# A change to a kernel

A Trainium2 kernel in Tile for eight cores. Each change is traced through the code before it is run; then its result is given, and at the end why.

## The inputs

From the reference program:

~~~python
D_MODEL = 1024
BATCH = 1
SEQ = 128
DEPTH = 2
DEC_BATCH = 1
DEC_SEQ = 512
PAST_LEN = 128
GRID_W = 64
N_MIXERS = 2
N_MLA = (DEPTH + 1) // 2
N_CONV = DEPTH // 2
N_HEADS = 8
Q_LORA = 512
KV_LORA = 256
QK_NOPE = 128
QK_ROPE = 64
QK_DIM = QK_NOPE + QK_ROPE
V_DIM = 128
ROPE_THETA = 10000.0
CONV_WIDTH = 31
CONV_PAD = (CONV_WIDTH - 1) // 2
D_FF = ((8 * D_MODEL // 3 + 255) // 256) * 256
Q_BLOCK = 128
EPS = 1e-6
kernel_name = "hybrid_mla_conformer_diffusion_step"
_drawn_inputs = setup_float32
def setup_float32(seed: int = 0) -> dict:
    key = jax.random.key(0)
    ks = iter(jax.random.split(key, 64))
    f32 = jnp.float32
    def w(shape, fan_in, mult=1.0):
        return jax.random.normal(next(ks), shape, f32) * (mult * fan_in ** -0.5)
    def gain(shape):
        return 1.0 + 0.02 * jax.random.normal(next(ks), shape, f32)
    def bias(shape):
        return 0.01 * jax.random.normal(next(ks), shape, f32)
    D = D_MODEL
    return {
        "x_prompt": jax.random.normal(next(ks), (BATCH, SEQ, D), f32),
        "x_sample": jax.random.normal(next(ks), (DEC_BATCH, DEC_SEQ, D), f32),
        "cache_ckv": jax.random.normal(next(ks), (DEC_BATCH, N_MLA, PAST_LEN, KV_LORA), f32),
        "cache_kpe": jax.random.normal(next(ks), (DEC_BATCH, N_MLA, PAST_LEN, QK_ROPE), f32),
        "c": jax.random.normal(next(ks), (DEC_BATCH, D), f32),
        "c_ctx": jax.random.normal(next(ks), (D,), f32),
        "w_mod": w((DEPTH, D, 6 * D), D, 0.5),
        "b_mod": bias((DEPTH, 6 * D)),
        "norm_mix": gain((DEPTH, D)),
        "norm_ffn": gain((DEPTH, D)),
        "mla_w_dq": w((N_MLA, D, Q_LORA), D),
        "mla_q_norm": gain((N_MLA, Q_LORA)),
        "mla_w_uq": w((N_MLA, Q_LORA, N_HEADS * QK_DIM), Q_LORA),
        "mla_w_dkv": w((N_MLA, D, KV_LORA + QK_ROPE), D),
        "mla_kv_norm": gain((N_MLA, KV_LORA)),
        "mla_w_ukv": w((N_MLA, KV_LORA, N_HEADS * (QK_NOPE + V_DIM)), KV_LORA),
        "mla_q_hnorm": gain((N_MLA, QK_DIM)),
        "mla_k_hnorm": gain((N_MLA, QK_DIM)),
        "mla_w_o": w((N_MLA, N_HEADS * V_DIM, D), N_HEADS * V_DIM),
        "conv_w_pw1": w((N_CONV, D, 2 * D), D),
        "conv_b_pw1": bias((N_CONV, 2 * D)),
        "conv_w_dw": w((N_CONV, CONV_WIDTH, D), CONV_WIDTH),
        "conv_b_dw": bias((N_CONV, D)),
        "conv_ln_g": gain((N_CONV, D)),
        "conv_ln_b": bias((N_CONV, D)),
        "conv_w_pw2": w((N_CONV, D, D), D),
        "conv_b_pw2": bias((N_CONV, D)),
        "ffn_w_gate": w((DEPTH, D, D_FF), D),
        "ffn_w_up": w((DEPTH, D, D_FF), D),
        "ffn_w_down": w((DEPTH, D_FF, D), D_FF),
    }
def setup_float32(seed=0):
    import zlib
    import numpy as np
    out = dict(_drawn_inputs(seed))
    spreads = {}
    factors = {'cache_ckv': 6.065,
     'cache_kpe': 8.0,
     'b_mod': 4.171,
     'norm_mix': 2.968,
     'norm_ffn': 6.611,
     'mla_q_norm': 8.0,
     'mla_kv_norm': 2.949,
     'mla_q_hnorm': 8.0,
     'mla_k_hnorm': 8.0,
     'conv_b_pw1': 64.0,
     'conv_b_dw': 52.423,
     'conv_ln_g': 64.0,
     'conv_ln_b': 64.0,
     'conv_b_pw2': 64.0}
    for name, (base, spread) in spreads.items():
        noise = np.random.default_rng([zlib.crc32(name.encode()), seed]).standard_normal(out[name].shape)
        drawn = base * np.exp(spread * noise) if base else spread * noise
        out[name] = __import__('jax').numpy.asarray(drawn.astype(out[name].dtype))
    for name, factor in factors.items():
        out[name] = (out[name] * factor).astype(out[name].dtype)
    return out
def setup_inputs():
    return {k: jnp.asarray(v).astype(jnp.bfloat16) for k, v in setup_float32(0).items()}
~~~

## The kernel

This version passes the check below. Parts that the changes do not touch are left out, as marked.

~~~python
import numpy as np
from concourse import mybir, bass
from concourse.masks import make_identity
BF = mybir.dt.bfloat16
F32 = mybir.dt.float32
F16 = mybir.dt.float16
AF = mybir.ActivationFunctionType
ALU = mybir.AluOpType
AX = mybir.AxisListType
EPS = 1e-6
OFF_B = 0
OFF_C = 13312
MT = [(0, 128), (128, 256), (256, 352)]
C8 = ("core_a", "core_b", "hbm")
def input_shard_spec():
    return {
        "x_prompt": (None, C8, None),
        "x_sample": (None, C8, None),
        "c": (None, C8),
        "c_ctx": (C8,),
        "w_mod": (None, C8, None),
        "norm_mix": (None, C8),
# ... lines 23 to 61 left out
CH = [(0, 128), (128, 384), (384, 640)]
CV = [(0, 128), (128, 368), (368, 640)]
def token_tiles(c0, c1):
    return [(p, min(p + 128, c1)) for p in range(c0, c1, 128)]
def cond_of(c0):
    return 0 if c0 == 0 else 1
def kernel(tc, ins, outs):
# ... lines 69 to 74 left out
    pid = nc.sync.partition_id()
    pidg = nc.gpsimd.partition_id()
    from contextlib import ExitStack
    with ExitStack() as es:
        P = es.enter_context(tc.sbuf_pool(name="main", bufs=1))
        V = es.enter_context(tc.sbuf_pool(name="overlay", bufs=1))
        W2 = es.enter_context(tc.sbuf_pool(name="work", bufs=2))
        PS = es.enter_context(tc.psum_pool(name="ps", bufs=1))
        def wide():
            return PS.tile([128, 1024], F32, name="wide", tag="wide", bufs=2)
        def mid(dt=F32):
            return PS.tile([128, 512 if dt == F32 else 1024], dt, name="mid", tag="mid", bufs=2)
        def small():
            return PS.tile([128, 512], F32, name="small", tag="small", bufs=2)
        def after(dma, inst):
            tc.add_manual_dep(
                dma.ins, inst.ins.name,
                mybir.DependencyInfo(mybir.DependencyClass.Sync, mybir.DependencyReason.DATA),
                reason="load issued after this point")
        x0r = P.tile([128, 8, 80], BF, name="x0r")
        m0r = P.tile([128, 8, 33], F32, name="m0r")
        mar = P.tile([128, 8, 48], F32, name="mar")
        mor = P.tile([128, 8, 14], F32, name="mor")
        EB = P.tile([128, 5120], F16, name="EB")
        EKS = EB[:, 0:1536].rearrange("p (t f) -> p t f", t=3)
        EKP = EB[:, 1536:1920].rearrange("p (t f) -> p t f", t=3)
        EQ = EB[:, 1920:4480].rearrange("p (t f) -> p t f", t=4)
        FIN = P.tile([128, 5, 1024], BF, name="FIN")
        O = P.tile([128, 8, 640], BF, name="O")
        Y = [P.tile([128, 8, 642], BF, name=f"Y{i}") for i in range(2)]
        Y.append(Y[0])
        Z = O
        AC = P.tile([128, 3, 8, 640], BF, name="AC")
        STR = [P.tile([128, 8, 3], F32, name=f"STR{i}") for i in range(9)]
        STL = [P.tile([128, 8, 6], F32, name=f"STL{i}") for i in range(3)]
        shared = [x0r, m0r, mar, mor, EB, FIN, O, Y[0], Y[1], AC, *STR, *STL]
        cc = es.enter_context(
            tc.collective(replica_groups=rg, shared_outs=[t[:] for t in shared], sems=64)
        )
        semi = iter(cc.sems)
        es.enter_context(tc.manual_schedule())
        def send(dst, src, **kw):
            s = next(semi)
            inc = cc.remote_dma_broadcast_einops(dst, src, remote_sem=s, **kw)
            cc.wait_inc(s, inc, acquire=[dst])
        AG = dict(repeat="R p f -> S p R f")
        A2A = dict(rearrange="R p S f -> S p R f")
        EG = dict(repeat="R p t f -> S p t (R f)")
        wm = AC[:].rearrange("p m r f -> p (m r f)")[:, 0:12288].rearrange("p (l f) -> p l f", l=2)
        wm0 = P.tile([128, 2048], BF, name="wm0")
        xt = V.tile([80, 1024], BF, name="xt", offset=OFF_C)
        cf = P.tile([128, 2], BF, name="cf")
        rowsA = P.tile([128, 128], BF, name="rowsA")
        rowsK = P.tile([32, 128], BF, name="rowsK")
        rowsQ = P.tile([32, 128], BF, name="rowsQ")
        rowsC = P.tile([48, 128], BF, name="rowsC")
        fill = P.tile([128, 512], BF, name="fill")
# ... lines 132 to 144 left out
        wdq = V.tile([128, 8, 512], BF, name="wdq", offset=OFF_B)
        wdkv = V.tile([128, 8, 320], BF, name="wdkv", offset=OFF_B + 8192)
# ... lines 147 to 149 left out
        ident = P.tile([128, 128], BF, name="ident")
        make_identity(nc, ident[:])
        nc.gpsimd.dma_start(out=rowsA[96:98, :], in_=ins["norm_mix"][:, :])
        nc.gpsimd.dma_start(out=rowsK[4:6, :], in_=ins["mla_kv_norm"].rearrange("o (a f) -> (o a) f", f=128))
        nc.gpsimd.dma_start(out=rowsK[6:10, :], in_=ins["mla_q_norm"].rearrange("o (a f) -> (o a) f", f=128))
        nc.gpsimd.dma_start(out=rowsK[1:2, :], in_=ins["mla_k_hnorm"][:, 0:128])
        nc.gpsimd.dma_start(out=rowsK[3:4, 0:64], in_=ins["mla_k_hnorm"][:, 128:192])
        identh = P.tile([128, 128], F16, name="identh")
        ones = fill[:, 0:128]
        mean1 = P.tile([128, 1], BF, name="mean1")
        nc.vector.memset(mean1[:], 1.0 / 1024)
        mhalf = P.tile([128, 16], F32, name="mhalf")
        part = {}
        for key in ((0, 128), (0, 368), (1, 128), (1, 368)):
            part[key] = P.tile([128, 6], F32, name=f"part{key[0]}_{key[1]}")
            nc.gpsimd.memset(part[key][:], 1.0)
        nc.vector.memset(mhalf[:], -0.5)
        epsc = P.tile([128, 2], F32, name="epsc")
        nc.vector.memset(epsc[:, 0:1], EPS)
        nc.vector.memset(epsc[:, 1:2], float(-0.5 * np.log(192.0)))
        fb = [P.tile([128, 6, 2], F32, name=f"fb{l}") for l in range(2)]
        ek = P.tile([128, 3, 80], F16, name="ek")
        nc.vector.memset(ek[64:128, 2, :], 0.0)
        gp = P.tile([128, 158], BF, name="gp")
        gs = P.tile([128, 542], BF, name="gs")
        for t, n in ((gp, 158), (gs, 542)):
            nc.vector.memset(t[:, 0:15], 0.0)
# ... lines 177 to 180 left out
        def warm(n, tile=None):
            ps = tile if tile is not None else small()
            for _ in range(n):
                nc.tensor.matmul(ps[:, 0:512], lhsT=ones, rhs=fill[:], start=True, stop=True)
        def powhalf(out, in_):
            p, n = out.shape[0], out.shape[1]
            nc.gpsimd.tensor_tensor(out=out, in0=in_, in1=mhalf[:p, :n], op=ALU.pow)
        def act_rsqrt(out, in_, scale, tmp, bias=None):
            p = out.shape[0]
            nc.scalar.activation(tmp, in_, AF.Ln, bias=epsc[:p, 0:1], scale=scale)
            nc.scalar.activation(out, tmp, AF.Exp, scale=-0.5, **({"bias": bias} if bias is not None else {}))
        nb_c = P.tile([128, 2], F32, name="nb_c")
        nc.vector.tensor_scalar(out=nb_c[:], in0=cf[:], scalar1=-1.0, scalar2=80.0, op0=ALU.mult, op1=ALU.min)
        nc.scalar.activation(nb_c[:], nb_c[:], AF.Exp)
        nc.vector.tensor_scalar(out=nb_c[:], in0=nb_c[:], scalar1=1.0, scalar2=None, op0=ALU.add)
        nc.vector.reciprocal(nb_c[:], nb_c[:])
        scb = P.tile([128, 2], F16, name="scb")
        nc.vector.tensor_tensor(out=scb[:], in0=nb_c[:], in1=cf[:], op=ALU.mult)
        ssx = P.tile([128, 1], F32, name="ssx")
        rsx = P.tile([128, 1], F32, name="rsx")
        ltmp = P.tile([128, 5], F32, name="ltmp")
        junk = V.tile([128, 1024], BF, name="junk", offset=OFF_C + 4096)
        nc.scalar.activation(junk[:80, :], xt[:], AF.Square, accum_out=ssx[:80])
        act_rsqrt(rsx[:80], ssx[:80], 1.0 / 1024, ltmp[:80, 0:1])
        warm(9)
        rpa = mid(BF)
        nc.tensor.transpose(rpa[:, 0:128], rowsA[:], ident[:])
        colA = P.tile([128, 4], F32, name="colA")
        bm8 = P.tile([128, 96], F32, name="bm8")
        m0s = P.tile([128, 33], F32, name="m0s")
# ... lines 211 to 214 left out
        for b in range(16):
            nc.tensor.matmul(mps[:, 2 * b:2 * b + 2], lhsT=wm0[:, b * 128:(b + 1) * 128], rhs=scb[:], start=True, stop=True)
        warm(3, mid())
        m0_ready = nc.vector.tensor_tensor(
            out=m0s[:, 0:32].rearrange("p (b c) -> p b c", c=2),
            in0=mps[:, 0:32].rearrange("p (b c) -> p b c", c=2),
            in1=bm8[:, 0:16].unsqueeze(2).broadcast_to([128, 16, 2]), op=ALU.add)
        send(m0r[:], m0s[:], **AG)
        xn = V.tile([80, 1024], F16, name="xn", offset=OFF_C + 2048)
        nc.vector.tensor_scalar(out=xn[:], in0=xt[:], scalar1=rsx[:80], scalar2=None, op0=ALU.mult)
        xnp = mid(F16)
        for k in range(8):
            nc.tensor.transpose(xnp[:, k * 80:(k + 1) * 80], xn[:, k * 128:(k + 1) * 128], identh[:80, :80])
        xnT = V.tile([128, 8, 80], F16, name="xnT", offset=OFF_C + 11648)
# ... lines 229 to 231 left out
        colK = P.tile([128, 32], F32, name="colK")
# ... lines 233 to 237 left out
        kcs = P.tile([64, 1024], F16, name="kcs")
        nc.sync.dma_start(out=kcs[:], in_=kcs_d[:])
        dr = P.tile([64, 256], F16, name="dr")
        nc.sync.dma_start(out=dr[:], in_=dr_d[:])
        ukv = P.tile([128, 2, 256], BF, name="ukv")
        nc.sync.dma_start(out=ukv[:], in_=ins["mla_w_ukv"][0].rearrange("(k p) f -> p k f", p=128))
        cch = P.tile([128, 320], BF, name="cch")
        nc.sync.dma_start(out=cch[:, 0:256], in_=ins["cache_ckv"][0, 0])
        nc.sync.dma_start(out=cch[:, 256:320], in_=ins["cache_kpe"][0, 0])
        uqw = P.tile([128, 4, 192], BF, name="uqw")
        tab = P.tile([128, 640], F16, name="tab")
        M0 = P.tile([128, 16, 2], F32, name="M0")
        nc.vector.tensor_reduce(out=M0[:].rearrange("p b c -> p (b c)"), in_=m0r[:, :, 0:32].rearrange("p r b -> p b r"), op=ALU.add, axis=AX.X)
        G0 = P.tile([128, 8, 2], F32, name="G0")
        nc.vector.scalar_tensor_tensor(out=G0[:], in0=M0[:, 8:16, :], scalar=1.0, in1=m0r[:, :, 32:33].broadcast_to([128, 8, 2]), op0=ALU.add, op1=ALU.mult)
        hx = V.tile([128, 8, 80], F32, name="hx", offset=OFF_C + 6144)
        hh = V.tile([128, 8, 80], F16, name="hh", offset=OFF_C + 8704)
        for c, a, b, eng, k1 in ((1, 16, 80, nc.vector, 5), (0, 0, 16, nc.gpsimd, 8)):
            eng.tensor_tensor(out=hx[:, 0:k1, a:b], in0=xnT[:, 0:k1, a:b], in1=G0[:, 0:k1, c:c + 1].broadcast_to([128, k1, b - a]), op=ALU.mult)
            eng.tensor_tensor(out=hh[:, 0:k1, a:b], in0=hx[:, 0:k1, a:b], in1=M0[:, 0:k1, c:c + 1].broadcast_to([128, k1, b - a]), op=ALU.add)
        for k in range(5, 8):
            nc.scalar.activation(hh[:, k, 16:80], xnT[:, k, 16:80], AF.Identity, scale=G0[:, k, 1:2], bias=M0[:, k, 1:2])
        xps = mid(BF)
        for k in range(8):
            nc.tensor.transpose(xps[:, k * 80:(k + 1) * 80], xt[:, k * 128:(k + 1) * 128], ident[:80, :80])
        xsend = P.tile([128, 8, 80], BF, name="xsend")
        nc.vector.tensor_copy(colK[:], rpk[:, 0:32])
        nc.vector.tensor_copy(xsend[:], xps[:, 0:640].rearrange("p (s f) -> p s f", s=8))
        def compress(ps, w, nt, t0, t1):
            for t in range(t0, t1):
                a, b = nt[t]
                for k in range(8):
                    nc.tensor.matmul(ps[:b - a, t * 80:(t + 1) * 80], lhsT=w[:, k, a:b], rhs=hh[:, k, :], start=k == 0, stop=k == 7)
        def token_sum(sq, nt, ps):
            for t in range(nt):
                nc.tensor.matmul(ps, lhsT=ones, rhs=sq[:, t * 80:(t + 1) * 80], start=t == 0, stop=t == nt - 1)
        kvp = wide()
        compress(kvp, wdkv, [(0, 128), (128, 256), (256, 320)], 0, 3)
        kng, khp = colK[:, 1:2], colK[:64, 3:4]
        QT = [(0, 128), (128, 256), (256, 384), (384, 512)]
        sqkv = V.tile([128, 160], F16, name="sqkv", offset=OFF_C + 9984)
        nc.scalar.activation(sqkv[:], kvp[:, 0:160], AF.Square, scale=1.0 / 16)
        pe_ready = nc.scalar.activation(ek[:64, 2, :], kvp[:64, 160:240], AF.Copy)
        send(EKS[:64, 2:3], ek[:64, 2:3, 16:80], **EG)
        send(EKP[:64, 2:3], ek[:64, 2:3, 0:16], **EG)
        qps = wide()
        compress(qps, wdq, QT, 0, 1)
        token_sum(sqkv, 2, kvp[:, 512:592])
        compress(qps, wdq, QT, 1, 4)
        rsk = P.tile([128, 80], F32, name="rsk")
        act_rsqrt(rsk[:], kvp[:, 512:592], 1.0, rsk[:])
        for t in range(2):
            ek_ready = nc.vector.scalar_tensor_tensor(out=ek[:, t, :], in0=kvp[:, t * 80:(t + 1) * 80], scalar=colK[:, 4 + t:5 + t], in1=rsk[:], op0=ALU.mult, op1=ALU.mult)
        send(EKS[:, 0:2], ek[:, 0:2, 16:80], **EG)
        send(EKP[:, 0:2], ek[:, 0:2, 0:16], **EG)
        colQ = P.tile([128, 32], F32, name="colQ")
        kpg = P.tile([64, 1024], F16, name="kpg")
        nc.vector.tensor_scalar(out=kpg[:], in0=kcs[:], scalar1=khp, scalar2=None, op0=ALU.mult)
        cps = mid(BF)
        nc.tensor.transpose(cps[:, 0:128], cch[:, 0:128], ident[:])
        nc.tensor.transpose(cps[:, 128:256], cch[:, 128:256], ident[:])
        nc.tensor.transpose(cps[:64, 256:384], cch[:, 256:320], ident[:])
        ccT = P.tile([128, 2, 128], BF, name="ccT")
        kpc = P.tile([64, 128], F16, name="kpc")
        csg = P.tile([128, 640], F16, name="csg")
        def load_wm(l, a, b, gate=None):
            for x in range(a, b, 1024):
                d = nc.sync.dma_start(out=wm[:, l, x:x + 1024], in_=ins["w_mod"][l, :, x:x + 1024])
                if gate is not None and x == a:
                    after(d, gate)
        wow = P.tile([128, 8, 128], BF, name="wow")
        wgu = [P.tile([128, 8, 704], BF, name="wgu0"), None]
        wd = [P.tile([128, 3, 8, 128], BF, name=f"wd{l}") for l in range(2)]
        def pieces_gu(l):
            g = ins["ffn_w_gate"][l].rearrange("(k p) f -> p k f", p=128)
            u = ins["ffn_w_up"][l].rearrange("(k p) f -> p k f", p=128)
            return [(wgu[l][:, k:k + 4, o:o + 352], w[:, k:k + 4, :]) for k in (0, 4) for o, w in ((0, g), (352, u))]
        def pieces_d(l):
            v = ins["ffn_w_down"][l].rearrange("(r q) f -> q r f", q=352)
            return [(wd[l][:b - a, m], v[a:b]) for m, (a, b) in enumerate(MT)]
        def load(pieces, gates=()):
            for n, (o, i) in enumerate(pieces):
                d = nc.sync.dma_start(out=o, in_=i)
                if n < len(gates):
                    after(d, gates[n])
        d = nc.sync.dma_start(out=uqw[:], in_=ins["mla_w_uq"][0].rearrange("(k p) f -> p k f", p=128))
        after(d, pe_ready)
        nc.sync.dma_start(out=tab[:], in_=cs_d[:])
        nc.sync.dma_start(out=rowsQ[0:1, :], in_=ins["mla_q_hnorm"][:, 0:128])
        nc.sync.dma_start(out=rowsQ[1:2, 0:64], in_=ins["mla_q_hnorm"][:, 128:192])
        qh4 = ins["mla_q_hnorm"][:, 128:192].rearrange("o (a b c) -> o a b c", a=2, b=2)
        rw4 = rowsQ[1:2, 64:128].rearrange("o (a b c) -> o a b c", a=2, b=2)
        nc.sync.dma_start(out=rw4[:, :, 0, :], in_=qh4[:, :, 1, :])
        nc.sync.dma_start(out=rw4[:, :, 1, :], in_=qh4[:, :, 0, :])
        nc.sync.dma_start(out=rowsQ[2:4, :], in_=ins["norm_ffn"][:, :])
        load_wm(0, 2048, 4096, gate=ek_ready)
        B_ = [OFF_B]
        C_ = [OFF_C]
        def ov(which, shape, dt, name):
            n = int(np.prod(shape[1:])) * (4 if dt == F32 else 2)
            t = V.tile(shape, dt, name=name, offset=which[0])
            which[0] += (n + 31) // 32 * 32
            return t
        kcos = ov(B_, [64, 768], F16, "kcos")
        ksin = ov(B_, [64, 512], F16, "ksin")
        sqkp = ov(B_, [64, 768], F16, "sqkp")
        sqk = ov(B_, [128, 768], F16, "sqk")
        rkb = ov(C_, [128, 768], F32, "rkb")
        knh = ov(C_, [128, 768], F16, "knh")
        vv = ov(C_, [128, 6, 128], BF, "vv")
        k2h = ov(C_, [128, 768], F16, "k2h")
        eq = P.tile([128, 4, 80], F16, name="eq")
        KP = [(256, 768), (0, 256)]
        sqq = V.tile([128, 320], F16, name="sqq", offset=OFF_C + 10304)
        nc.scalar.activation(sqq[:], qps[:, 0:320], AF.Square, scale=1.0 / 16)
        nc.scalar.activation(sqkp[:, 256:768], EKS[:64, 2, :], AF.Square, scale=1.0 / 16)
        token_sum(sqq, 4, qps[:, 512:592])
        nc.vector.tensor_tensor(out=kcos[:, 256:768], in0=EKS[:64, 2, :], in1=kpg[:, 0:512], op=ALU.mult)
        nc.vector.tensor_tensor(out=ksin[:], in0=EKS[:64, 2, :], in1=kpg[:, 512:1024], op=ALU.mult)
        rsq_ = P.tile([128, 80], F32, name="rsq")
        act_rsqrt(rsq_[:], qps[:, 512:592], 0.5, rsq_[:])
        nc.scalar.activation(ccT[:], cps[:, 0:256].rearrange("p (k f) -> p k f", k=2), AF.Copy)
        nc.scalar.activation(kpc[:], cps[:64, 256:384], AF.Copy)
        eq_ready = nc.vector.tensor_tensor(out=eq[:], in0=qps[:, 0:320].rearrange("p (t f) -> p t f", t=4), in1=rsq_[:].unsqueeze(1).broadcast_to([128, 4, 80]), op=ALU.mult)
        send(EQ, eq[:], **EG)
        nc.scalar.activation(sqkp[:, 128:256], kpc[:], AF.Square, scale=1.0 / 16)
        nc.scalar.activation(sqkp[:, 0:128], EKP[:64, 2, :], AF.Square, scale=1.0 / 16)
        nc.vector.tensor_scalar(out=kcos[:, 128:256], in0=kpc[:], scalar1=khp, scalar2=None, op0=ALU.mult)
        nc.vector.tensor_scalar(out=kcos[:, 0:128], in0=EKP[:64, 2, :], scalar1=khp, scalar2=None, op0=ALU.mult)
        load_wm(0, 4096, 6144, gate=eq_ready)
        load_wm(1, 0, 6144)
        nc.sync.dma_start(out=wow[:], in_=ins["mla_w_o"][0].rearrange("(k p) f -> p k f", p=128))
        skb = [mid(), small()]
        kd = [mid(), small()]
        kn = wide()
        for k in range(2):
            nc.tensor.matmul(kn[:, 512:1024], lhsT=ukv[:, k, 0:128], rhs=EKS[:, k, :], start=k == 0, stop=k == 1)
        for a, r in ((256, EKP[:, 0:2]), (384, ccT[:])):
            for k in range(2):
                nc.tensor.matmul(kn[:, a:a + 128], lhsT=ukv[:, k, 0:128], rhs=r[:, k, :], start=k == 0, stop=k == 1)
        for i, (a, b) in enumerate(KP):
            nc.scalar.activation(sqk[:, a:b], kn[:, 256 + a:256 + b], AF.Square, scale=1.0 / 16)
            nc.tensor.matmul(skb[i][:, 0:b - a], lhsT=ones[:64, :], rhs=sqkp[:, a:b], start=True, stop=False)
            if i == 0:
                nc.tensor.matmul(kd[0][:], lhsT=dr[:, 0:128], rhs=kcos[:, 256:768], start=True, stop=False)
                nc.tensor.matmul(kd[0][:], lhsT=dr[:, 128:256], rhs=ksin[:], start=False, stop=True)
            else:
                nc.tensor.matmul(kd[1][:, 0:256], lhsT=dr[:, 0:128], rhs=kcos[:, 0:256], start=True, stop=True)
            nc.tensor.matmul(skb[i][:, 0:b - a], lhsT=ones, rhs=sqk[:, a:b], start=False, stop=True)
        kpc_g = ov(C_, [128, 256], F32, "kpc_g")
        nc.scalar.activation(kpc_g[:], kn[:, 256:512], AF.Copy, scale=kng)
        for i, (a, b) in enumerate(KP):
            act_rsqrt(rkb[:, a:b], skb[i][:, 0:b - a], 256.0 / 192, rkb[:, a:b])
        nc.tensor.matmul(kn[:, 0:32], lhsT=rowsQ[:], rhs=ident[:32, :32], start=True, stop=True)
        uqf = P.tile([128, 4, 256], F16, name="uqf")
        for k in range(4):
# ... lines 394 to 396 left out
        for a in range(2):
            nc.vector.tensor_scalar(out=rov[:, :, a, 0, :], in0=pev[:, :, a, 1, :], scalar1=-1.0, scalar2=None, op0=ALU.mult)
            nc.vector.tensor_copy(rov[:, :, a, 1, :], pev[:, :, a, 0, :])
        nc.vector.tensor_copy(colQ[:], kn[:, 0:32])
        nc.vector.tensor_copy(colA[:, 2:4], colQ[:, 2:4])
        nc.vector.tensor_scalar(out=csg[:], in0=tab[:], scalar1=colQ[:, 1:2], scalar2=None, op0=ALU.mult)
        for i, (a, b) in enumerate(KP):
            nc.vector.tensor_tensor(out=k2h[:, a:b], in0=kd[i][:, 0:b - a], in1=rkb[:, a:b], op=ALU.mult)
            if i == 0:
                nc.vector.scalar_tensor_tensor(out=knh[:, a:b], in0=kn[:, 256 + a:256 + b], scalar=kng, in1=rkb[:, a:b], op0=ALU.mult, op1=ALU.mult)
            else:
                nc.gpsimd.tensor_tensor(out=knh[:, a:b], in0=kpc_g[:], in1=rkb[:, a:b], op=ALU.mult)
        EQv = EQ.rearrange("p t (r f) -> p t r f", f=80)
        QP = [(512, 16, 80, 128), (128, 0, 16, 0)]
        qw = wide()
        qp = [qw[:, 512:1024], qw[:, 384:512]]
        qn, vps = [mid(), small()], [mid(), small()]
        for ps, w0 in ((qp, 128), (qn, 0)):
            for i, (n, x, y, _) in enumerate(QP):
                for k in range(4):
                    nc.tensor.matmul(ps[i][:, 0:n], lhsT=uqf[:, k, w0:w0 + 128], rhs=EQv[:, k, :, x:y], start=k == 0, stop=k == 3)
        send(x0r[:], xsend[:], **A2A)
        for t in range(6):
            if t == 0:
                lh = EKP
            elif t == 1:
                lh = ccT
# ... lines 424 to 426 left out
            for k in range(2):
                nc.tensor.matmul(o, lhsT=lh[:, k, :], rhs=ukv[:, k, 128:256], start=k == 0, stop=k == 1)
        sqn = ov(B_, [128, 640], F16, "sqn")
        sqp = ov(B_, [64, 640], F16, "sqp")
        qng = ov(B_, [128, 640], F16, "qng")
        q2 = ov(B_, [128, 640], F16, "q2")
        for i, (n, _, _, o) in enumerate(QP):
            nc.scalar.activation(sqp[:, o:o + n], qp[i][:64, 0:n], AF.Square, scale=1.0 / 16)
            nc.vector.tensor_tensor(out=q2[:, o:o + n], in0=qp[i][:, 0:n], in1=csg[:, o:o + n], op=ALU.mult)
        for i, (n, _, _, o) in enumerate(QP):
            nc.scalar.activation(sqn[:, o:o + n], qn[i][:, 0:n], AF.Square, scale=1.0 / 16)
        nc.vector.tensor_scalar(out=qng[:, 128:640], in0=qn[0][:], scalar1=colQ[:, 0:1], scalar2=None, op0=ALU.mult)
        nc.scalar.activation(qng[:, 0:128], qn[1][:, 0:128], AF.Copy, scale=colQ[:, 0:1])
        warm(2, wide())
        nc.vector.tensor_copy(vv[:, 2:6], vps[0][:].rearrange("p (t f) -> p t f", t=4))
        nc.vector.tensor_copy(vv[:, 0:2], vps[1][:, 0:256].rearrange("p (t f) -> p t f", t=2))
        stq = small()
        rqc = P.tile([128, 5], F32, name="rqc")
        rqn = P.tile([128, 5], F32, name="rqn")
        def query_rstd(t0, t1):
            for t in range(t0, t1):
                nc.tensor.matmul(stq[:, t:t + 1], lhsT=sqn[:, t * 128:(t + 1) * 128], rhs=ones[:, 0:1], start=True, stop=False)
                nc.tensor.matmul(stq[:, t:t + 1], lhsT=sqp[:, t * 128:(t + 1) * 128], rhs=ones[:64, 0:1], start=False, stop=True)
            act_rsqrt(rqc[:, t0:t1], stq[:, t0:t1], 256.0 / 192, ltmp[:, t0:t1], bias=epsc[:, 1:2])
            return nc.vector.tensor_scalar(out=rqn[:, t0:t1], in0=rqc[:, t0:t1], scalar1=-1.0, scalar2=None, op0=ALU.mult)
        r_q = query_rstd(0, 2)
        nc.gpsimd.dma_start(out=rowsC[0:31, :], in_=ins["conv_w_dw"][0])
        nc.gpsimd.dma_start(out=rowsC[32:33, :], in_=ins["conv_ln_g"][:, :])
        nc.gpsimd.dma_start(out=rowsC[33:34, :], in_=ins["conv_ln_b"][:, :])
        nc.gpsimd.dma_start(out=rowsC[34:35, :], in_=ins["conv_b_dw"][:, :])
        nc.gpsimd.dma_start(out=rowsC[35:36, :], in_=ins["conv_b_pw1"][:, bass.ds(pidg * 128, 128)])
        nc.gpsimd.dma_start(out=rowsC[36:37, :], in_=ins["conv_b_pw1"][:, bass.ds(pidg * 128 + 1024, 128)])
        bp2 = P.tile([1, 128], BF, name="bp2")
        nc.gpsimd.dma_start(out=bp2[:], in_=ins["conv_b_pw2"][:, :])
        osend = P.tile([128, 640], BF, name="osend")
        def scores(i):
            qs = slice(i * 128, (i + 1) * 128)
            s = mid() if i == 0 else wide()
            if i == 0:
                parts, lo, hi, kts = [(0, 128, 0)], 0, 128, [0]
            else:
                parts, lo, hi, kts = [(512, 512, 256), (384, 128, 128)], 384, 1024, [1, 2, 3, 4, 5]
            for off, n, kc in parts:
                nc.tensor.matmul(s[:, off:off + n], lhsT=qng[:, qs], rhs=knh[:, kc:kc + n], start=True, stop=False)
                nc.tensor.matmul(s[:, off:off + n], lhsT=q2[:, qs], rhs=k2h[:, kc:kc + n], start=False, stop=True)
            return [i, qs, s[:, lo:hi], None, hi - lo, kts]
        def rowmax(h):
            i, s = h[0], h[2]
            mx = W2.tile([128, 1], F32, name="mx")
            nc.vector.tensor_reduce(out=mx[:], in_=s, op=ALU.max, axis=AX.X)
            nb = W2.tile([128, 1], F32, name="nb")
            nc.vector.tensor_tensor(out=nb[:], in0=mx[:], in1=rqn[:, i:i + 1], op=ALU.mult)
            h[3] = nb
        def expo(h):
            i, qs, s, nb, nk, kts = h
            pe_ = W2.tile([128, 640], BF, name="pe_")
            rsum = W2.tile([128, 1], F32, name="rsum")
            r = nc.scalar.activation(pe_[:, 0:nk], s, AF.Exp, bias=nb[:], scale=rqc[:, i:i + 1], accum_out=rsum[:])
            h[2:4] = [pe_, rsum]
            return r
        def soft(h):
            i, qs, pe_, rsum, nk, kts = h
            rinv = W2.tile([128, 1], F32, name="rinv")
            nc.vector.reciprocal(rinv[:], rsum[:])
            nc.vector.tensor_scalar(out=pe_[:, 0:nk], in0=pe_[:, 0:nk], scalar1=rinv[:], scalar2=None, op0=ALU.mult)
        def turn(h):
            i, qs, pe_, rsum, nk, kts = h
            tp = mid(BF)
            for n in range(len(kts)):
                nc.tensor.transpose(tp[:, n * 128:(n + 1) * 128], pe_[:, n * 128:(n + 1) * 128], ident[:])
            h.append(tp)
        def turn_copy(h):
            nk, tp = h[4], h[6]
            pT = W2.tile([128, 640], BF, name="pT")
            r = nc.scalar.activation(pT[:, 0:nk], tp[:, 0:nk], AF.Copy)
            h.append(pT)
            return r
        def values(h):
            i, qs, kts, pT = h[0], h[1], h[5], h[7]
            op = small()
            for n, kt in enumerate(kts):
                nc.tensor.matmul(op[:, 0:128], lhsT=vv[:, kt, :], rhs=pT[:, n * 128:(n + 1) * 128], start=n == 0, stop=n == len(kts) - 1)
            nc.vector.tensor_copy(osend[:, qs], op[:, 0:128])
        def send_o(c0, c1):
            send(O[:, :, c0:c1], osend[:, c0:c1], **AG)
        mas = P.tile([128, 3, 8, 2], F32, name="mas")
        mos = P.tile([128, 8, 7, 2], F32, name="mos")
        MA = P.tile([128, 3, 8, 2], BF, name="MA")
        MO = P.tile([128, 7, 2], F32, name="MO")
        Gn = [P.tile([128, 2], F32, name=f"G{i}") for i in range(3)]
# ... lines 517 to 519 left out
        g2b = P.tile([128, 2], BF, name="g2b")
        def cond_mm(n0, n1):
            if n0 == 0:
                cond_ps.append(small())
            mpr = cond_ps[0]
            for n in range(n0, n1):
                l, j = (0, n + 2) if n < 4 else (1, n - 4)
                for f in range(8):
                    b = j * 8 + f
                    o = (n * 8 + f) * 2
                    nc.tensor.matmul(mpr[:, o:o + 2], lhsT=wm[:, l, b * 128:(b + 1) * 128], rhs=scb[:], start=True, stop=True)
        def cond_send():
            mpr = cond_ps[0]
            mv = mpr[:, 0:160].rearrange("p (n f c) -> p n f c", n=10, c=2)
            bv = bm8[:, 16:96].rearrange("p (n f) -> p n f", n=10)
            nc.vector.tensor_tensor(out=mas[:], in0=mv[:, 1:8:3], in1=bv[:, 1:8:3].unsqueeze(3).broadcast_to([128, 3, 8, 2]), op=ALU.add)
            mo = mos[:].rearrange("p s j c -> p j s c")
            nc.vector.tensor_tensor(out=mo[:, 0], in0=mv[:, 0], in1=bv[:, 0].unsqueeze(2).broadcast_to([128, 8, 2]), op=ALU.add)
            for u in range(2):
                g = nc.vector.tensor_tensor(out=mo[:, 1 + u:7:2], in0=mv[:, 2 + u:10:3], in1=bv[:, 2 + u:10:3].unsqueeze(3).broadcast_to([128, 3, 8, 2]), op=ALU.add)
            send(mar[:], mas[:].rearrange("p a f c -> p (a f c)"), **AG)
            send(mor[:], mos[:].rearrange("p s j c -> p s (j c)"), **A2A)
            return g
        def cond_sum_a():
            nc.vector.tensor_reduce(out=MO[:].rearrange("p j c -> p (j c)"), in_=mor[:].rearrange("p r b -> p b r"), op=ALU.add, axis=AX.X)
            nc.vector.tensor_scalar(out=Gn[0][:], in0=MO[:, 1, :], scalar1=1.0, scalar2=colA[:, 2:3], op0=ALU.add, op1=ALU.mult)
        def cond_sum_b():
            with nc.allow_low_precision("matmul operand"):
                nc.vector.tensor_reduce(out=MA[:].rearrange("p a f c -> p (a f c)"), in_=mar[:].rearrange("p r b -> p b r"), op=ALU.add, axis=AX.X)
            for i in range(2):
                nc.vector.tensor_copy(Y[i][:, :, 0:2], MA[:, i])
            nc.vector.tensor_copy(g2b[:], MO[:, 6, :])
            for G, j, n in ((Gn[1], 3, 1), (Gn[2], 5, 3)):
                nc.vector.tensor_scalar(out=G[:], in0=MO[:, j, :], scalar1=1.0, scalar2=colA[:, n:n + 1], op0=ALU.add, op1=ALU.mult)
        xres = P.tile([128, 640], F32, name="xres")
        ysend = [P.tile([128, 640], BF, name=f"ysend{i}") for i in range(3)]
        strs = iter(STR)
        def norm_a(i, c0, c1):
            n = c1 - c0
            splits = [(c0, c1)]
            for a, b in splits:
                nc.vector.tensor_scalar(out=ysend[i][:, a:b], in0=xres[:, a:b], scalar1=Gn[i][:, cond_of(a):cond_of(a) + 1], scalar2=None, op0=ALU.mult)
            send(Y[i][:, :, 2 + c0:2 + c1], ysend[i][:, c0:c1], **AG)
            sq = W2.tile([128, 272], BF, name="sq")
            r = nc.scalar.activation(sq[:, 0:n], xres[:, c0:c1], AF.Square)
            return i, c0, c1, sq, r
        def norm_b(h):
# ... lines 567 to 571 left out
            sts = W2.tile([128, 3], F32, name="sts") if len(full) == nt else part[0, c0]
            for t, (a, b) in enumerate(tiles):
                nc.tensor.matmul(stp[:b - a, t:t + 1], lhsT=sq[:, a - c0:b - c0], rhs=mean1[:], start=True, stop=True)
            nf = len(full)
            nc.vector.tensor_scalar(out=sts[:, 0:nf], in0=stp[:, 0:nf], scalar1=EPS / 8, scalar2=None, op0=ALU.add)
            if nf < nt:
                w = tiles[-1][1] - tiles[-1][0]
                nc.vector.tensor_scalar(out=sts[:w, nf:nt], in0=stp[:w, nf:nt], scalar1=EPS / 8, scalar2=None, op0=ALU.add)
            sr = next(strs)
            send(sr[:, :, 0:nt], sts[:, 0:nt], **AG)
            return i, c0, c1, tiles, sr
        def bcast_rows(cols, tiles, ps):
            for t, (a, b) in enumerate(tiles):
                n = b - a
                nc.tensor.matmul(ps[:, a - tiles[0][0]:b - tiles[0][0]], lhsT=cols[:n, t:t + 1].broadcast_to([n, 128]), rhs=ident[:n, 0:n], start=True, stop=True)
        def rows_a(h):
            i, c0, c1, tiles, sr = h
            nt = len(tiles)
            ss = W2.tile([128, 3], F32, name="ss")
            nc.vector.tensor_reduce(out=ss[:, 0:nt], in_=sr[:, :, 0:nt].rearrange("p r t -> p t r"), op=ALU.add, axis=AX.X)
            rs = W2.tile([128, 3], BF, name="rs")
            powhalf(rs[:, 0:nt], ss[:, 0:nt])
            return c0, c1, tiles, rs
        def rows_b(h):
            c0, c1, tiles, rs = h
            ps = mid()
            bcast_rows(rs, tiles, ps)
            rb = W2.tile([128, 272], BF, name="rb")
            nc.scalar.activation(rb[:, 0:c1 - c0], ps[:, 0:c1 - c0], AF.Copy)
            return rb
        def gate_mm(l, m, i, c0, c1):
            a, b = MT[m]
            M = b - a
            y0, y1 = (0 if c0 == 0 else c0 + 2), c1 + 2
            ps = wide()
            for u in range(2):
                for k in range(8):
                    nc.tensor.matmul(ps[:M, 512 * u:512 * u + y1 - y0], lhsT=wgu[l][:, k, 352 * u + a:352 * u + b], rhs=Y[i][:, k, y0:y1], start=k == 0, stop=k == 7)
            return ps
        def gate_act(l, m, ps, c0, c1, rb):
            a, b = MT[m]
            M, n, c = b - a, c1 - c0, cond_of(c0)
            t2 = W2.tile([128, 2, 272], BF, name="t2")
# ... lines 615 to 619 left out
            nc.vector.tensor_tensor(
                out=t2[:M, :, 0:n], in0=pv[:, :, z:z + n],
                in1=rb[:M, 0:n].unsqueeze(1).broadcast_to([M, 2, n]), op=ALU.mult)
            sg = W2.tile([128, 272], BF, name="sg")
            ac = W2.tile([128, 272], BF, name=f"ac{m}")
            nc.scalar.activation(sg[:M, 0:n], t2[:M, 0, 0:n], AF.Silu, bias=fb[l][:M, m, c:c + 1])
            r = nc.vector.scalar_tensor_tensor(out=ac[:M, 0:n], in0=t2[:M, 1, 0:n], scalar=fb[l][:M, 3 + m, c:c + 1], in1=sg[:M, 0:n], op0=ALU.add, op1=ALU.mult)
            send(AC[:M, m, :, c0:c1], ac[:M, 0:n], **AG)
            return r
        def wo_a(c0, c1):
# ... lines 630 to 633 left out
            if c == 0:
                x0v, f = x0r[:, :, 0:16], 16
            else:
                x0v, f = x0r[:, (c0 - 128) // 64:(c1 - 128) // 64, 16:80], 64
            nc.vector.scalar_tensor_tensor(
                out=xres[:, c0:c1].rearrange("p (r f) -> p r f", f=f), in0=ps[:, 0:n].rearrange("p (r f) -> p r f", f=f),
                scalar=g1[0][:, c:c + 1], in1=x0v, op0=ALU.mult, op1=ALU.add)
            return norm_a(0, c0, c1)
        def add_res(ps, g, c0, c1):
            c = cond_of(c0)
            return nc.vector.scalar_tensor_tensor(out=xres[:, c0:c1], in0=ps[:, 0:c1 - c0], scalar=g[:, c:c + 1], in1=xres[:, c0:c1], op0=ALU.mult, op1=ALU.add)
        def down0_mm(ps, c0, c1, ms):
            for m in ms:
                M = MT[m][1] - MT[m][0]
                for r in range(8):
                    nc.tensor.matmul(ps[:, 0:c1 - c0], lhsT=wd[0][:M, m, r, :], rhs=AC[:M, m, r, c0:c1], start=m == 0 and r == 0, stop=m == 2 and r == 7)
        def down0(c0, c1):
            ps = mid()
            down0_mm(ps, c0, c1, range(3))
            add_res(ps, g2[0], c0, c1)
            return norm_a(1, c0, c1)
# ... lines 655 to 715 left out
        cwc = P.tile([128, 48], F32, name="cwc")
        nc.scalar.activation(cwc[:], dwp[:, 0:48], AF.Copy)
        dgw = V.tile([128, 31, 128], BF, name="dgw", offset=OFF_C)
        def taps(k0, k1):
            for k in range(k0, k1):
                nc.vector.tensor_scalar(out=dgw[:, k, :], in0=ident[:], scalar1=cwc[:, k:k + 1], scalar2=0.5, op0=ALU.mult, op1=ALU.mult)
        A, B, C = range(3)
        pw1 = P.tile([128, 8, 256], BF, name="pw1")
        pw1v = ins["conv_w_pw1"][0].rearrange("(k p) f -> p k f", p=128)
        pw2 = P.tile([128, 8, 128], BF, name="pw2")
        wgu[1] = V.tile([128, 8, 704], BF, name="wgu1", offset=OFF_B)
        gu1 = pieces_gu(1)
        def gate(l, m, i, c, rb):
            return gate_act(l, m, gate_mm(l, m, i, *c), *c, rb)
        g = gate_mm(0, 0, 0, *CH[A])
# ... lines 731 to 734 left out
        taps(0, 4)
        r = gate(0, 1, 0, CH[A], rb)
        load(d0[1:2], [r])
        rab = rows_a(n0[B])
        n0.append(wo_a(*CH[C]))
        r = gate(0, 2, 0, CH[A], rb)
        load(d0[2:3], [r])
        g = gate_mm(0, 0, 0, *CH[B])
# ... lines 743 to 746 left out
        taps(4, 9)
        sps = mid(F16)
        nc.tensor.transpose(sps[:, 0:128], EKP[:, 0, :], identh[:])
        nc.tensor.transpose(sps[:, 128:256], EKP[:, 1, :], identh[:])
        nc.tensor.transpose(sps[:, 256:320], EKP[:64, 2, :], identh[:64, :64])
        sto = P.tile([128, 320], BF, name="sto")
# ... lines 753 to 772 left out
        pba = P.tile([128, 2], F32, name="pba")
        pbg = P.tile([128, 2], F32, name="pbg")
# ... lines 775 to 777 left out
        zsend = P.tile([128, 640], BF, name="zsend")
        def pw1_mm(c0, c1):
            y0, y1 = (0 if c0 == 0 else c0 + 2), c1 + 2
            ps = wide()
            for u in (1, 0):
                for k in range(8):
                    nc.tensor.matmul(ps[:, 512 * u:512 * u + y1 - y0], lhsT=pw1[:, k, 128 * u:128 * u + 128], rhs=Y[1][:, k, y0:y1], start=k == 0, stop=k == 7)
            return ps
        def glu(ps, c0, c1, rb):
            n, c = c1 - c0, cond_of(c0)
            t2 = W2.tile([128, 2, 272], BF, name="t2")
# ... lines 789 to 795 left out
            tg = W2.tile([128, 272], BF, name="sg")
# ... lines 797 to 801 left out
        def conv_mm(ci, k0, k1):
            d0, d1 = CV[ci]
            m = d1 - d0
            if k0 == 0:
                cvs[ci] = mid()
            src, base = (gp, d0) if d0 == 0 else (gs, d0 - 128)
            for k in range(k0, k1):
                nc.tensor.matmul(cvs[ci][:, 0:m], lhsT=dgw[:, k, :], rhs=src[:, base + k:base + k + m], start=k == 0, stop=k == 30)
        def conv_a(ci):
            d0, d1 = CV[ci]
            m = d1 - d0
            cv = cvs[ci]
            ycb = W2.tile([128, 272], BF, name="ycb")
            sqc = W2.tile([128, 272], BF, name="sqc")
            nc.scalar.activation(sqc[:, 0:m], cv[:, 0:m], AF.Square, bias=cwc[:, 34:35])
            r = nc.vector.tensor_scalar(out=ycb[:, 0:m], in0=cv[:, 0:m], scalar1=cwc[:, 34:35], scalar2=None, op0=ALU.add)
            return ci, ycb, r, sqc
        def conv_b(h):
# ... lines 820 to 825 left out
            sts = W2.tile([128, 6], F32, name="stl") if nf == nt else part[1, d0]
# ... lines 827 to 835 left out
        def ln_a(ci, eng):
            tiles = token_tiles(*CV[ci])
            nt = len(tiles)
            ss = W2.tile([128, 6], F32, name="lss")
# ... lines 840 to 842 left out
            va = W2.tile([128, 3], F32, name="va")
# ... lines 844 to 846 left out
            rs = W2.tile([128, 3], BF, name="lrs")
            powhalf(rs[:, 0:nt], va[:, 0:nt])
            mr = W2.tile([128, 3], BF, name="lmr")
            nc.gpsimd.tensor_tensor(out=mr[:, 0:nt], in0=mu, in1=rs[:, 0:nt], op=ALU.mult)
            return rs, mr
        def ln_b(ci, st, ycb):
# ... lines 853 to 859 left out
            yn = W2.tile([128, 272], F32, name="yn")
# ... lines 861 to 865 left out
        xb = P.tile([128, 640], BF, name="xb")
        def pw2_stage(ci):
            c0, c1 = CV[ci]
            ps = mid()
            for k in range(8):
                nc.tensor.matmul(ps[:, 0:c1 - c0], lhsT=pw2[:, k, :], rhs=Z[:, k, c0:c1], start=k == 0, stop=False)
            nc.tensor.matmul(ps[:, 0:c1 - c0], lhsT=bp2[:], rhs=fill[0:1, 0:c1 - c0], start=False, stop=True)
            add_res(ps, g1[1], c0, c1)
            r = norm_a(2, c0, c1)
            nc.gpsimd.tensor_copy(xb[:, c0:c1], xres[:, c0:c1])
            return r
# ... lines 877 to 914 left out
        gbc = P.tile([128, 2, 128], F32, name="gbc")
        x3t = P.tile([128, 5, 128], BF, name="x3t")
        def x3_turn(t0, t1):
            xtp = mid(BF)
            for t in range(t0, t1):
                nc.tensor.transpose(xtp[:, t * 128:(t + 1) * 128], xb[:, t * 128:(t + 1) * 128], ident[:])
            nc.scalar.activation(x3t[:, t0:t1], xtp[:, t0 * 128:t1 * 128].rearrange("p (t f) -> p t f", f=128), AF.Copy)
        def down1_mm(ps, t, ms):
            for m in ms:
                M = MT[m][1] - MT[m][0]
                for r in range(8):
                    nc.tensor.matmul(ps[:, 0:128], lhsT=AC[:M, m, r, t * 128:(t + 1) * 128], rhs=wd[1][:M, m, r, :], start=m == 0 and r == 0, stop=m == 2 and r == 7)
        def out1(ps, t):
            ft = W2.tile([128, 128], F32, name="ft")
            nc.vector.tensor_tensor(out=ft[:], in0=ps[:, 0:128], in1=gbc[:, 0 if t == 0 else 1, :], op=ALU.mult)
            fo = W2.tile([128, 128], BF, name="fo")
            nc.vector.tensor_tensor(out=fo[:], in0=ft[:], in1=x3t[:, t, :], op=ALU.add)
            send(FIN[:, t].rearrange("p (r f) -> p r f", r=8), fo[:], **AG)
            dst = outs[0][0] if t == 0 else outs[1][0, (t - 1) * 128:t * 128, :]
            nc.sync.dma_start(out=dst, in_=FIN[:, t])
# ... lines 935 to 966 left out
        D, E = (368, 512), (512, 640)
# ... lines 968 to 986 left out
~~~

## The check

Each version is built for the chip and then run in the instruction-level simulator with its race detector on. The run must end, and the outputs must be finite and agree with the reference within bounds. A version can fail by a data race, a semaphore race, a deadlock, NaN or inf, wrong values, a read of memory that it has not written, or a refusal by the build. The simulator fills memory that was never written with NaN and refuses most reads of bytes that still belong to an earlier tile. Tile gives a tile its slot at its first write; tiles of one tag take their slots in the order in which the code first writes them, while other ready work may be reordered; a deadlock over slots is found when the kernel is built.

## Change 1, to the kernel above

~~~diff
--- before.py
+++ after.py
@@ -99,6 +99,7 @@
         EKS = EB[:, 0:1536].rearrange("p (t f) -> p t f", t=3)
         EKP = EB[:, 1536:1920].rearrange("p (t f) -> p t f", t=3)
         EQ = EB[:, 1920:4480].rearrange("p (t f) -> p t f", t=4)
+        EQS = P.tile([1, 8, 80], F32, name="EQS")
         FIN = P.tile([128, 5, 1024], BF, name="FIN")
         O = P.tile([128, 8, 640], BF, name="O")
         Y = [P.tile([128, 8, 642], BF, name=f"Y{i}") for i in range(2)]
@@ -107,7 +108,7 @@
         AC = P.tile([128, 3, 8, 640], BF, name="AC")
         STR = [P.tile([128, 8, 3], F32, name=f"STR{i}") for i in range(9)]
         STL = [P.tile([128, 8, 6], F32, name=f"STL{i}") for i in range(3)]
-        shared = [x0r, m0r, mar, mor, EB, FIN, O, Y[0], Y[1], AC, *STR, *STL]
+        shared = [EQS, x0r, m0r, mar, mor, EB, FIN, O, Y[0], Y[1], AC, *STR, *STL]
         cc = es.enter_context(
             tc.collective(replica_groups=rg, shared_outs=[t[:] for t in shared], sems=64)
         )
@@ -164,6 +165,8 @@
             part[key] = P.tile([128, 6], F32, name=f"part{key[0]}_{key[1]}")
             nc.gpsimd.memset(part[key][:], 1.0)
         nc.vector.memset(mhalf[:], -0.5)
+        qec = P.tile([1, 1], F32, name="qec")
+        nc.vector.memset(qec[:], EPS * 192 / 256)
         epsc = P.tile([128, 2], F32, name="epsc")
         nc.vector.memset(epsc[:, 0:1], EPS)
         nc.vector.memset(epsc[:, 1:2], float(-0.5 * np.log(192.0)))
@@ -290,6 +293,9 @@
             ek_ready = nc.vector.scalar_tensor_tensor(out=ek[:, t, :], in0=kvp[:, t * 80:(t + 1) * 80], scalar=colK[:, 4 + t:5 + t], in1=rsk[:], op0=ALU.mult, op1=ALU.mult)
         send(EKS[:, 0:2], ek[:, 0:2, 16:80], **EG)
         send(EKP[:, 0:2], ek[:, 0:2, 0:16], **EG)
+        eq = P.tile([128, 4, 80], F16, name="eq")
+        eq_ready = nc.vector.tensor_copy(eq[:], qps[:, 0:320].rearrange("p (t f) -> p t f", t=4))
+        send(EQ, eq[:], **EG)
         colQ = P.tile([128, 32], F32, name="colQ")
         kpg = P.tile([64, 1024], F16, name="kpg")
         nc.vector.tensor_scalar(out=kpg[:], in0=kcs[:], scalar1=khp, scalar2=None, op0=ALU.mult)
@@ -330,7 +336,7 @@
         nc.sync.dma_start(out=rw4[:, :, 0, :], in_=qh4[:, :, 1, :])
         nc.sync.dma_start(out=rw4[:, :, 1, :], in_=qh4[:, :, 0, :])
         nc.sync.dma_start(out=rowsQ[2:4, :], in_=ins["norm_ffn"][:, :])
-        load_wm(0, 2048, 4096, gate=ek_ready)
+        load_wm(0, 2048, 4096, gate=eq_ready)
         B_ = [OFF_B]
         C_ = [OFF_C]
         def ov(which, shape, dt, name):
@@ -346,7 +352,6 @@
         knh = ov(C_, [128, 768], F16, "knh")
         vv = ov(C_, [128, 6, 128], BF, "vv")
         k2h = ov(C_, [128, 768], F16, "k2h")
-        eq = P.tile([128, 4, 80], F16, name="eq")
         KP = [(256, 768), (0, 256)]
         sqq = V.tile([128, 320], F16, name="sqq", offset=OFF_C + 10304)
         nc.scalar.activation(sqq[:], qps[:, 0:320], AF.Square, scale=1.0 / 16)
@@ -354,17 +359,14 @@
         token_sum(sqq, 4, qps[:, 512:592])
         nc.vector.tensor_tensor(out=kcos[:, 256:768], in0=EKS[:64, 2, :], in1=kpg[:, 0:512], op=ALU.mult)
         nc.vector.tensor_tensor(out=ksin[:], in0=EKS[:64, 2, :], in1=kpg[:, 512:1024], op=ALU.mult)
-        rsq_ = P.tile([128, 80], F32, name="rsq")
-        act_rsqrt(rsq_[:], qps[:, 512:592], 0.5, rsq_[:])
+        qeps = P.tile([1, 80], F32, name="qeps")
+        nc.vector.tensor_scalar(out=qeps[:], in0=qps[0:1, 512:592], scalar1=0.5, scalar2=EPS, op0=ALU.mult, op1=ALU.add)
+        send(EQS[:], qeps[:], **AG)
         nc.scalar.activation(ccT[:], cps[:, 0:256].rearrange("p (k f) -> p k f", k=2), AF.Copy)
         nc.scalar.activation(kpc[:], cps[:64, 256:384], AF.Copy)
-        eq_ready = nc.vector.tensor_tensor(out=eq[:], in0=qps[:, 0:320].rearrange("p (t f) -> p t f", t=4), in1=rsq_[:].unsqueeze(1).broadcast_to([128, 4, 80]), op=ALU.mult)
-        send(EQ, eq[:], **EG)
-        nc.scalar.activation(sqkp[:, 128:256], kpc[:], AF.Square, scale=1.0 / 16)
-        nc.scalar.activation(sqkp[:, 0:128], EKP[:64, 2, :], AF.Square, scale=1.0 / 16)
         nc.vector.tensor_scalar(out=kcos[:, 128:256], in0=kpc[:], scalar1=khp, scalar2=None, op0=ALU.mult)
         nc.vector.tensor_scalar(out=kcos[:, 0:128], in0=EKP[:64, 2, :], scalar1=khp, scalar2=None, op0=ALU.mult)
-        load_wm(0, 4096, 6144, gate=eq_ready)
+        load_wm(0, 4096, 6144)
         load_wm(1, 0, 6144)
         nc.sync.dma_start(out=wow[:], in_=ins["mla_w_o"][0].rearrange("(k p) f -> p k f", p=128))
         skb = [mid(), small()]
@@ -372,11 +374,12 @@
         kn = wide()
         for k in range(2):
             nc.tensor.matmul(kn[:, 512:1024], lhsT=ukv[:, k, 0:128], rhs=EKS[:, k, :], start=k == 0, stop=k == 1)
+        nc.scalar.activation(sqk[:, 256:768], kn[:, 512:1024], AF.Square, scale=1.0 / 16)
         for a, r in ((256, EKP[:, 0:2]), (384, ccT[:])):
             for k in range(2):
                 nc.tensor.matmul(kn[:, a:a + 128], lhsT=ukv[:, k, 0:128], rhs=r[:, k, :], start=k == 0, stop=k == 1)
+        nc.scalar.activation(sqk[:, 0:256], kn[:, 256:512], AF.Square, scale=1.0 / 16)
         for i, (a, b) in enumerate(KP):
-            nc.scalar.activation(sqk[:, a:b], kn[:, 256 + a:256 + b], AF.Square, scale=1.0 / 16)
             nc.tensor.matmul(skb[i][:, 0:b - a], lhsT=ones[:64, :], rhs=sqkp[:, a:b], start=True, stop=False)
             if i == 0:
                 nc.tensor.matmul(kd[0][:], lhsT=dr[:, 0:128], rhs=kcos[:, 256:768], start=True, stop=False)
@@ -406,6 +409,9 @@
                 nc.vector.scalar_tensor_tensor(out=knh[:, a:b], in0=kn[:, 256 + a:256 + b], scalar=kng, in1=rkb[:, a:b], op0=ALU.mult, op1=ALU.mult)
             else:
                 nc.gpsimd.tensor_tensor(out=knh[:, a:b], in0=kpc_g[:], in1=rkb[:, a:b], op=ALU.mult)
+        qer = P.tile([1, 640], F32, name="qer")
+        for a, b, x, y in ((0, 128, 0, 16), (128, 640, 16, 80)):
+            nc.gpsimd.tensor_copy(qer[:, a:b].rearrange("p (r f) -> p r f", r=8), EQS[:, :, x:y])
         EQv = EQ.rearrange("p t (r f) -> p t r f", f=80)
         QP = [(512, 16, 80, 128), (128, 0, 16, 0)]
         qw = wide()
@@ -446,8 +452,10 @@
         def query_rstd(t0, t1):
             for t in range(t0, t1):
                 nc.tensor.matmul(stq[:, t:t + 1], lhsT=sqn[:, t * 128:(t + 1) * 128], rhs=ones[:, 0:1], start=True, stop=False)
-                nc.tensor.matmul(stq[:, t:t + 1], lhsT=sqp[:, t * 128:(t + 1) * 128], rhs=ones[:64, 0:1], start=False, stop=True)
-            act_rsqrt(rqc[:, t0:t1], stq[:, t0:t1], 256.0 / 192, ltmp[:, t0:t1], bias=epsc[:, 1:2])
+                nc.tensor.matmul(stq[:, t:t + 1], lhsT=sqp[:, t * 128:(t + 1) * 128], rhs=ones[:64, 0:1], start=False, stop=False)
+                nc.tensor.matmul(stq[:, t:t + 1], lhsT=qer[:, t * 128:(t + 1) * 128], rhs=qec[:], start=False, stop=True)
+            nc.scalar.activation(ltmp[:, t0:t1], stq[:, t0:t1], AF.Ln, scale=256.0 / 192)
+            nc.scalar.activation(rqc[:, t0:t1], ltmp[:, t0:t1], AF.Exp, scale=-0.5, bias=epsc[:, 1:2])
             return nc.vector.tensor_scalar(out=rqn[:, t0:t1], in0=rqc[:, t0:t1], scalar1=-1.0, scalar2=None, op0=ALU.mult)
         r_q = query_rstd(0, 2)
         nc.gpsimd.dma_start(out=rowsC[0:31, :], in_=ins["conv_w_dw"][0])
~~~

### Trace

1. The hunks in order.
 a. `EQS`, [1, 8, 80] F32, 2560 bytes on the main pool.
 b. `EQS` joins `shared`.
 c. `qec`, [1, 1] F32, memset to EPS * 192 / 256.
 d. `eq` is now a plain copy of `qps[:, 0:320]`, sent to `EQ` right after the `EKP[:, 0:2]` send.
 e. `load_wm(0, 2048, 4096)` gates on `eq_ready`.
 f. The old `eq` allocation goes.
 g. `rsq_` and its Ln/Exp go; `qeps` [1, 80] is sent to `EQS`; the old `eq` product and its send go; two `sqkp` Square lines go; the gate of `load_wm(0, 4096, 6144)` goes.
 h. The `sqk` Squares move out of the `KP` loop, before the `skb` matmuls.
 i. `qer` [1, 640] F32 is filled by GpSimd from `EQS`.
 j. `query_rstd` adds a third matmul with K = 1 per column, and Ln loses its bias.

2. Is the early `eq` copy safe? `compress(qps, wdq, QT, 1, 4)` comes before it and fills columns 80:320; t = 0 filled 0:80. Four column blocks of 80 give 320, so every byte read is written. The copy is on VectorE, from PSUM, to F16 in SBUF, which is allowed. `qps` is a [128, 1024] F32 tile, two banks; `token_sum(sqq, 4, qps[:, 512:592])` writes the second bank while columns 0:320 are in the first, so the copy and that write do not share a bank. The Square into `sqq` also reads the first bank, and the Trainium skill's PSUM page says that even two readers on one bank and quadrant collide unless ordered. Both accesses are inside one tile, and Tile serializes two engines on a bank of one tensor. Closed.

3. Does the mathematics still hold without the normalisation? Formerly q was multiplied by r, with 1/r² = 0.5 · S + EPS, where S is the sum of squares over 256. `qeps` is exactly 0.5 · S + EPS, per token. With raw q, the head sum of squares over 192 must be joined by EPS · `qeps`. The added matmul contributes `qeps` · EPS · 192/256 to `stq`, and the Ln scale 256/192 turns that into EPS · `qeps`. `rqc` then carries both normalisations, since raw scores times the new `rqc` have the same ratio. `qps` comes from unit-scale inputs through a fan-in scaled weight, so F16 holds it. Values agree.

4. Is `qer` in the right token order? For prompt columns a, b = 0, 128 and x, y = 0, 16: eight ranks of 16 give 128. For sample columns 128:640 and 16:80: eight of 64 give 512. `EQv` uses the same r-then-f order in `QP`. Tokens t = 0, 1 and 4 read `qer` at 0:128, 128:256 and 512:640, all filled. The source is SBUF, so GpSimd may read it. Closed by those two trips.

5. Are the added matmul's operands legal? lhsT is [1, 128], rhs is [1, 1], both F32, on partition 0 with K = 1, and output `stq[:, t:t + 1]` is [128, 1] F32. The first matmul of each t has start=True, and the following two accumulate; columns are closed one t after another. The next t's start clears only bits, and column t is already complete. Both operands of the new matmul are F32, and `qec` is written by VectorE long before.

6. Does the new send have its source and room? `qeps` is written on VectorE from `qps[0:1, 512:592]`, after `token_sum` fills it. `send` takes one semaphore and declares `acquire=[dst]`, so the `qer` copies follow the arrival through the tile's dependency. The pool of 64 semaphores grows in use by one; the total count of sends includes unprinted lines, so it cannot be formed. The space growth is 2560 + 2560 plus small tiles less `rsq`; the total cannot be formed either, since lines are left out.

7. Now the removed `sqkp` lines. Which bytes of `sqkp` are still written? `sqkp` is [64, 768] F16. The one remaining writer is `nc.scalar.activation(sqkp[:, 256:768], EKS[:64, 2, :], AF.Square, scale=1.0 / 16)`. The deleted lines wrote `sqkp[:, 128:256]` from `kpc` and `sqkp[:, 0:128]` from `EKP[:64, 2, :]`. No added line of the diff names `sqkp`; hunk h moves only `sqk`, a different tile of 128 partitions. From the allocation of `sqkp` to the `KP` loop the listing has no omission, so no unseen writer can fit there.

8. Who reads columns 0:256? The loop runs `KP = [(256, 768), (0, 256)]`. Trip i = 0: `rhs=sqkp[:, 256:768]`, written. Trip i = 1, the last: `nc.tensor.matmul(skb[1][:, 0:256], lhsT=ones[:64, :], rhs=sqkp[:, 0:256], start=True, stop=False)`. All 256 columns are unwritten.

9. What lies at those bytes? In `ov(B_, …)`, `kcos` takes 768 · 2 = 1536 bytes and `ksin` 512 · 2 = 1024, so `sqkp` starts at OFF_B + 2560. Columns 0:256 are bytes 2560 to 3072 of the overlay. `wdq` sits at OFF_B with 8 · 512 · 2 = 8192 bytes per partition, so these bytes last held `wdq` weights. The read therefore hits bytes of an earlier tile never rewritten under the name `sqkp`, which the check refuses. Were it allowed, `rkb[:, 0:256]` would take a wrong key norm for the prompt and cache keys.

10. Does the reorder of `sqk` add something worse? `sqk[:, 256:768]` reads `kn[:, 512:1024]` after its two matmuls, and `sqk[:, 0:256]` reads `kn[:, 256:512]` after both `a` trips. Both are complete before the `ones` matmuls use them. The ungated `load_wm(0, 4096, 6144)` writes disjoint columns of `wm` and loses only a delay; it reads nothing that `eq_ready` produced.

11. Weighing: the query rewrite traces clean, while the deletion of two `sqkp` writes leaves a matmul operand half without a writer on every core and every schedule. A build refusal over space or semaphores cannot be summed and nothing printed points at it. The forecast is a refused read at the i = 1 `skb` matmul of `sqkp[:, 0:256]`.

Verdict before the run: it reads memory that it has not written, or goes out of bounds (chance of passing: 3 in 100).

### Result

The version read memory that it had not written, or went out of bounds.

~~~text
concourse.bass_interp.WorkerFailure: Worker process crashed during simulation: 1 (exit code 1), 2 (exit code 1), 3 (exit code 1), 4 (exit code 1), 5 (exit code 1), 6 (exit code 1), 7 (exit code 1), 8 (exit code 1)
Worker 1 raised RuntimeError: Attempt to read data for sbuf tensor sqkp_424 (id: 91) accessed memory that's potentially conflicting with
- wdq_159 (line 146, id: 37)
(The other workers' errors are in this exception's `raised`, and on stderr.)
~~~

## Trying a fix

Steps 7 to 9 found this fault: `sqkp_424` is the tile whose columns 0:256 lost both writers, and `wdq_159` from line 146 is the earlier tile under them. A repair must supply those two Squares again, after `kpc` is filled and before the `KP` loop.

~~~diff
--- before.py
+++ after.py
@@ -365,4 +365,6 @@
         nc.scalar.activation(ccT[:], cps[:, 0:256].rearrange("p (k f) -> p k f", k=2), AF.Copy)
         nc.scalar.activation(kpc[:], cps[:64, 256:384], AF.Copy)
+        nc.scalar.activation(sqkp[:, 128:256], kpc[:], AF.Square, scale=1.0 / 16)
+        nc.scalar.activation(sqkp[:, 0:128], EKP[:64, 2, :], AF.Square, scale=1.0 / 16)
         nc.vector.tensor_scalar(out=kcos[:, 128:256], in0=kpc[:], scalar1=khp, scalar2=None, op0=ALU.mult)
         nc.vector.tensor_scalar(out=kcos[:, 0:128], in0=EKP[:64, 2, :], scalar1=khp, scalar2=None, op0=ALU.mult)
~~~

The three writes now cover columns 0:128, 128:256 and 256:768 of `sqkp`, so both trips of the `KP` loop read written bytes. The patch adds no tile and no send, and the failing version already got through the build. What the refused read may have hidden is the later query path: the one-partition `EQS` send, the K = 1 F32 matmul and the range of raw q in F16. Counted through, all three hold, so a pass is likely. Chance of passing: 88 in 100.

The patched version passed the check.

The run confirms the cause: with the two Squares back, the refusal is gone. The patch cures the fault and gives up only the deletion of those Squares; it was not run on a chip. "Counted through, all three hold" claims too much: lines 394 to 396, which prepare `uqf`, are left out, so the F16 range after it was a guess. The pass settles it only for these inputs; no hunk was run alone.

## Why change 1 failed

The deciding rule, that the simulator refuses most reads of bytes still belonging to an earlier tile, comes from the message and the stated check. Before the change the two Squares protected the `rhs` of the second trip: they filled its columns under the new name, and the first writes of a tile placed by offset wait for the last use of the tile written earlier on those bytes. By the code a chip would be harmed: `wdq` bits would enter the key norm of the prompt and cache keys (not run).

The trace in hindsight. Steps 7 to 9 decided it, and they hold. Step 3 is false in "unit-scale inputs": `hh` is `xnT` times `G0` plus `M0`, and `norm_mix` is scaled by 2.968. The patched version passes, so F16 held the raw `eq` for these inputs. That pass also settles for the check, though not for a chip, the one-row F32 matmul, the `EQS` send and the space and semaphore sums that step 6 could not form because lines are left out. Step 11 is false in "half without a writer": the 256 columns are a third of `sqkp` and the whole moving operand of the second trip's `skb` matmul. Step 11 ranked no second fault, and the pass showed none.

To carry over. When a change moves or deletes a block, list every column range the deleted lines wrote and find another writer for each range that a kept instruction still reads, above all in a tile placed by offset over an earlier one.
